# A change to a kernel

A Trainium2 kernel in raw Bass. Each change is traced through the code before it is run; then its result is given, and at the end why.

## The inputs

From the reference program:

~~~python
D_MODEL = 1024
BATCH = 1
SEQ = 256
DEPTH = 2
MIX_WIDTH = 2 * D_MODEL
RET_WIDTH = MIX_WIDTH // 4
SSD_WIDTH = MIX_WIDTH // 2
FOX_WIDTH = MIX_WIDTH // 4
RET_HEAD_DIM = 128
RET_HEADS = RET_WIDTH // RET_HEAD_DIM
SSD_HEAD_DIM = 64
SSD_HEADS = SSD_WIDTH // SSD_HEAD_DIM
SSD_GROUPS = 2
SSD_STATE = 128
CONV_K = 4
CONV_DIM = SSD_WIDTH + 2 * SSD_GROUPS * SSD_STATE
FOX_HEAD_DIM = 64
FOX_HEADS = FOX_WIDTH // FOX_HEAD_DIM
CHUNK = 128
Q_BLOCK = 128
ROPE_BASE = 10000.0
EPS = 1e-6
IN_SIZES = (RET_WIDTH, RET_WIDTH, RET_WIDTH, RET_WIDTH,
            CONV_DIM, SSD_HEADS, SSD_WIDTH,
            FOX_WIDTH, FOX_WIDTH, FOX_WIDTH, FOX_WIDTH,
            FOX_HEADS)
N_IN = sum(IN_SIZES)
IN_OFFSETS = tuple(int(v) for v in np.cumsum(IN_SIZES)[:-1])
GRID_W = 64
CTX_LEN = 256
CONV_DIM_2 = 512
CONV_K_2 = 31
MLSTM_HEADS = 4
MLSTM_DIM = 1024
MLSTM_HEAD_DIM = MLSTM_DIM // MLSTM_HEADS
MLSTM_CHUNK = 64
M_INIT = -1e30
ATTN_HEADS = 8
ATTN_KV_HEADS = 2
def setup_inputs(seed=0):
    out = dict(first_inputs(seed))
    for name, value in second_inputs(seed + 1).items():
        if name != "x":
            out[name + "_2"] = value
    return out
def setup_inputs(seed=0):
    import zlib
    import numpy as np
    out = dict(_drawn_inputs(seed))
    spreads = {}
    factors = {'norm_g': 5.324,
     'conv_b': 6.723,
     'd_skip': 9.439,
     'ssd_norm_g': 8.0,
     'b_forget': 3.666,
     'norm1_w_2': 7.552,
     'norm2_w_2': 6.51,
     'branch_gate_b_2': 8.0,
     'conv_dw_b_2': 8.0,
     'conv_ln_w_2': 8.0,
     'conv_ln_b_2': 8.0,
     'mlstm_norm_w_2': 8.0,
     'q_norm_w_2': 8.0,
     'k_norm_w_2': 8.0,
     'ffn_conv_b_2': 7.051}
    for name, (base, spread) in spreads.items():
        noise = np.random.default_rng([zlib.crc32(name.encode()), seed]).standard_normal(out[name].shape)
        drawn = base * np.exp(spread * noise) if base else spread * noise
        out[name] = jnp.asarray(drawn.astype(out[name].dtype))
    for name, factor in factors.items():
        out[name] = (out[name] * factor).astype(out[name].dtype)
    return out
~~~

## The kernel

This version passes the check below. Parts that the changes do not touch are left out, as marked.

~~~python
from contextlib import ExitStack
import numpy as np
import concourse.bass as bass
from concourse import mybir
F32 = mybir.dt.float32
F32R = mybir.dt.float32r
I32 = mybir.dt.int32
ALU = mybir.AluOpType
ACT = mybir.ActivationFunctionType
AX_X = mybir.AxisListType.X
P = 128
D = 1024
KT = D // P
SEQ = 256
# ... lines 15 to 26 left out
CONV_K, CONV_T = 4, 12
# ... lines 28 to 34 left out
TT = CTX + SEQ
DW_K, DW_T = 31, 4
M_HEADS, M_DH = 4, 256
A_HEADS, A_KV, A_DH = 8, 2, 64
# ... lines 39 to 41 left out
SSD_GATES = (("z", 0), ("rg", 0), ("z", 1), ("rg", 1), ("z", 2), ("fg", 0), ("z", 3), ("fg", 1))
# ... lines 43 to 54 left out
def shape_constants():
# ... lines 56 to 63 left out
    for name, half in (("rota", 64), ("rotb", 32)):
# ... lines 65 to 92 left out
    low = (p[:, None] <= p[None, :])
# ... lines 94 to 144 left out
def conditioning_slots():
    slots = {(blk, l): [("ada", blk, l, s) for s in range(12 * blk)] for blk in (1, 2) for l in range(DEPTH)}
    first = slots[1, 0][4:8] + slots[1, 0][0:4]
# ... lines 148 to 161 left out
    late = slots[2, 1]
# ... lines 163 to 168 left out
def weight_slots(w):
# ... lines 170 to 173 left out
    first, hosts = conditioning_slots()
# ... lines 175 to 181 left out
    for name, parts in main:
# ... lines 183 to 185 left out
def main_slots(w):
# ... lines 187 to 194 left out
    def head_rows(l, s):
        half = w["w_attn_out_2"].shape[1] // A_KV
# ... lines 197 to 208 left out
        for half in range(2):
            for s in range(4):
                yield ("wo", 1, l, s, half), out_rows(l, s, half)
    for l in range(DEPTH):
# ... lines 213 to 226 left out
        for b, (name, nk) in enumerate((("w_conv_out_2", 4), ("w_attn_out_2", 4), ("w_mlstm_out_2", 8))):
            gate = (0, 2, 1)[b]
# ... lines 229 to 242 left out
SPLIT_BUFS = 4
# ... lines 244 to 264 left out
RING, RING_OPEN = 5, 3
# ... lines 266 to 268 left out
def ring_places(names):
    kept = {name: l for l in range(DEPTH) for name in kept_slots(l)}
    order, last = list(range(RING)), [None] * RING
    places, prior, ahead_of_kept = [], [], {}
# ... lines 273 to 280 left out
        last[r] = name
# ... lines 282 to 292 left out
    def step(self, *names):
        self.n += 1
        for name in names:
            self.found[name] = (self.key, self.n)
        return self.sems[self.key], 1
    def wait_ge(self, sem, value):
        if self.seen.get(id(sem), 0) < value:
            self.eng.wait_ge(sem, value)
            self.seen[id(sem)] = value
def program(nc, w, out, known):
# ... lines 303 to 305 left out
    with ctx:
# ... lines 307 to 326 left out
        w_high = sb("w_high", [P, SPLIT_BUFS, KT, P], F32R)
# ... lines 328 to 345 left out
        MIXED_AT, ROW_PARTS_AT = 15152, 23088
        V1_AT, RETP_AT = 4864, 25344
        CACC_AT, MQ_AT, MK_AT, AQ_AT, MO_AT, EM_AT = 2304, 4352, 8448, 16768, 18816, 24960
        MV_AT, PB_AT, FREE_AT = 12544, 20864, 19584
# ... lines 350 to 352 left out
        mixed_low = under([P, 16, SEQ], MIXED_AT)
# ... lines 354 to 357 left out
        h_high = {"one": one_high, "mix": under([P, KT, TT], MV_AT), "gate": under([P, KT, TT], PB_AT), "up": under([P, KT, TT], FREE_AT),
# ... lines 359 to 371 left out
        arena = sb("arena", [P, N_ARENA])
# ... lines 373 to 399 left out
        A = Carve()
# ... lines 401 to 410 left out
        xconv = A(CONV_T, SEQ)
        fv = A(2, 512)
        fgs = A(4, SEQ)
        A.at += -A.at % 16
        assert A.at == MIXED_AT
        mixed = A(16, SEQ)
# ... lines 417 to 444 left out
        def mixed_high(t):
            return ssd_highs[t // 4][:, t % 4, :] if t < KT else one_high[:, t - KT, :]
# ... lines 447 to 521 left out
        split_halves = [(name, j) for name, _ in slots if split_part(name) for j in range(1 if name[0] == "mg" else 2)]
        half_no = {half: n for n, half in enumerate(split_halves)}
# ... lines 524 to 531 left out
        def half_raw(n):
            (name, j), (nk, columns) = split_halves[n], half_size(n)
# ... lines 534 to 536 left out
        def half_high(n):
            nk, columns = half_size(n)
            if columns == 2 * P:
                return w_high[:, n % SPLIT_BUFS, :, :].rearrange("p a b -> p (a b)").rearrange("p (k n) -> p k n", n=columns)
            return w_high[:, n % SPLIT_BUFS, 0:nk, 0:columns]
        def half_low(n):
            (name, j), (nk, columns) = split_halves[n], half_size(n)
            place = ring_low[:, place_of[slot_of[name]], :].rearrange("p (k n) -> p k n", k=KT)
            if columns == 2 * P:
                return place[:, j * nk:(j + 1) * nk, :]
            return place[:, 0:nk, j * P:j * P + columns]
# ... lines 548 to 552 left out
        def when(name):
            if known is None:
                return sems["pe"], 0
            key, value = known[name]
            return sems[key], value
        @block.sync
        def _(sync):
# ... lines 560 to 566 left out
            def load_slot(n):
                name, parts = slots[n]
                if prior_of[n] is not None and prior_of[n][0] == "kept":
                    kept_l = prior_of[n][1]
                    sp.wait_ge(*when(("h_high", "gate", kept_l, KT - 1)))
                    sp.wait_ge(*when(("used", ("bg", kept_l, 0, GATES_WHOLE - 1))))
                elif prior_of[n] is not None:
                    sp.wait_ge(*when(("used", prior_of[n])))
                for nk, c0, nn, src, *place in parts:
                    k0, p0, p1 = (place + [0, 0, P][len(place):])[0:3]
                    load(f"ring{place_of[n]}", slot_view(name)[p0:p1, k0:k0 + nk, c0:c0 + nn], src, ("slot", name))
# ... lines 578 to 589 left out
            for n in range(first_main + 1, len(slots)):
                if slots[n][0] == ("wo", 1, DEPTH - 1, 3, 1):
# ... lines 592 to 608 left out
        def _(tensor):
# ... lines 610 to 613 left out
            def unit(name, banks=None):
# ... lines 615 to 617 left out
                if bank_owner[b] is not None:
# ... lines 619 to 622 left out
            def take(name):
                pe.wait_ge(*when(("slot", name)))
                return slot_view(name)
            def mm(o, a, b, first=True, last=True):
                return tensor.matmul(o, a, b, start=first, stop=last)
            def strip(o, wt, j, rhs, nk=KT, first=True, last=True, k0=0):
# ... lines 629 to 635 stand in the diff
                parts = parts or phase
# ... lines 637 to 651 stand in the diff
                    pe.wait_ge(*when(("h_low",) + parts + (k0 + k,)))
                    i = mm(o, half_high(n)[:, k, :], low[:, k0 + k, lo:end], False, last and k == nk - 1)
                return i
            pe.wait_ge(*when("cst"))
            def group_sum(u, x, n, t, of=KT):
# ... lines 657 to 679 left out
            def first_layer(l):
                u = unit(("ssq1", l))
                for t in range(KT):
                    pe.wait_ge(*when(("sq1", l, t)))
                    i = group_sum(u, (xconv if l else h1)[:, t, :], SEQ, t)
# ... lines 685 to 688 left out
                def project_half(part, s, j, banks=None):
# ... lines 690 to 694 left out
                    i = split_strip(u, name, j, 0, one_low, end=SEQ)
# ... lines 696 to 712 left out
                def project_values(s, tiles):
                    name = ("rv", l, s)
                    if tiles[0] == 0:
# ... lines 716 to 718 left out
                    for k in tiles:
# ... lines 720 to 722 left out
                    if tiles[-1] == KT - 1:
# ... lines 724 to 774 left out
                for b in range(2):
                    for half in range(2):
                        u = unit(("xst", l, b, half))
                        for t in range(4):
                            pe.wait_ge(*when(("xconv", l, half * 4 + t)))
                            i = tensor.transpose(u[:, t * P:(t + 1) * P], xconv[:, half * 4 + t, b * P:(b + 1) * P], ident)
                        i.then_inc(*pe.step(("full", ("xst", l, b, half))))
                for g in range(SSD_GROUPS):
                    u = unit(("cb", l, g))
                    pe.wait_ge(*when(("xconv", l, 8 + g)))
                    pe.wait_ge(*when(("xconv", l, 10 + g)))
                    mm(u[:, 0:SEQ], xconv[:, 8 + g, 0:P], xconv[:, 10 + g, :])
                    mm(u[:, SEQ:CAUSAL], xconv[:, 8 + g, P:SEQ], xconv[:, 10 + g, P:SEQ]).then_inc(*pe.step(("full", ("cb", l, g))))
# ... lines 788 to 809 left out
                def ssd_step(t):
                    project_half(*SSD_GATES[t], 0, GATE_BANKS)
                    for h in (2 * t + 3, 2 * t + 4):
                        if h < SSD_HEADS:
                            ssd_decay(h)
                        if h == 2 * t + 3:
                            if t == KT - 1:
                                fox_scores(0)
                            project_half(*SSD_GATES[t], 1, GATE_BANKS)
# ... lines 819 to 839 left out
                    tensor.transpose(u[:, SEQ:CAUSAL], s[:, SEQ:CAUSAL], ident).then_inc(*pe.step(("full", ("foxt", l, h))))
# ... lines 841 to 852 left out
                def stats():
                    u = unit(("stats", l), FOXO_BANKS)
                    w = SEQ // 4
                    for h in range(RET_HEADS):
                        pe.wait_ge(*when(("retsq", l, h // 2)))
                        group_sum(u[:, h * w:(h + 1) * w], k1[:, h, :], SEQ, 0, 1)
                    for t in range(KT):
                        pe.wait_ge(*when(("usq", l, t)))
                        i = group_sum(u[:, RET_HEADS * w:(RET_HEADS + 1) * w], xconv[:, t, :], SEQ, t)
                    i.then_inc(*pe.step(("full", ("stats", l))))
# ... lines 863 to 867 left out
                    i.then_inc(*pe.step(("full", name)))
                for t in range(KT):
                    ssd_step(t)
                def project_out(s, half, j):
                    name = ("wo", 1, l, s, half)
                    if j == 0:
# ... lines 874 to 880 stand in the diff
                    if h % 2 == 0 and 0 < h < FOX_HEADS - 2:
                        fox_scores(h + 2)
                    if h % 2 == 0 and h:
# ... lines 884 to 891 stand in the diff
                        spread(("retr", l, h - 5), 2 * (h - 5), 2)
                fox_values(FOX_HEADS - 2)
                for s in range(4):
                    for j in range(2):
                        if l == DEPTH - 1 and s == 3:
                            (context_spread if j else context_sums)()
# ... lines 898 to 908 left out
            def result_sums():
                u, ug = unit("ssqf", (5,)), unit("ssqg", (6,))
                for t in range(KT):
                    pe.wait_ge(*when(("sqf", t)))
                    i = group_sum(u, xconv[:, t, :], SEQ, t)
# ... lines 914 to 922 left out
            def second_layer(l):
# ... lines 924 to 937 left out
                def keys(e, tiles):
                    c = slice(e * CTX, e * CTX + SEQ)
                    for k in tiles:
# ... lines 941 to 944 left out
                def values(e, tiles):
                    for k in tiles:
# ... lines 947 to 967 left out
                def project_slot(part, s, lo, branch=()):
                    name = (part, l) + branch + (s,)
                    take(name)
                    for j in range(2):
                        strip_name = (part, l) + branch + (2 * s + j,)
                        u = unit(strip_name)
                        i = split_strip(u[:, lo:TT], name, j, lo)
# ... lines 975 to 978 left out
                def project_values(n, banks=tuple(range(8))):
# ... lines 980 to 987 left out
                    for k in range(KT):
                        pe.wait_ge(*when(("h_high", "back", l, k)))
                        pe.wait_ge(*when(("w_high", halves[k])))
# ... lines 991 to 994 left out
                    for k in range(KT):
                        pe.wait_ge(*when(("w_low", halves[k])))
# ... lines 997 to 1100 left out
                for n in range(len(jobs)):
                    todo = quarters(n, len(jobs))
                    first = 1 if n else len(todo)
# ... lines 1104 to 1297 left out
        def bank(name):
            return ps[:, units[name], :]
        def full(name):
            return ("full", name)
        def read(name):
            return ("read", name)
        @block.scalar
        def _(scalar):
# ... lines 1306 to 1310 left out
            scalar.activation(c_row[:, 0, :], c_row[:, 0, :], ACT.Silu).then_inc(*a.step(("silu", 0)))
            def high_parts(phase, n):
                while split_next[0] <= min(n, last_half[phase]):
                    m = split_next[0]
                    split_next[0] += 1
                    a.wait_ge(*when(("slot", split_halves[m][0])))
                    if m >= SPLIT_BUFS:
                        a.wait_ge(*when(("used_half", m - SPLIT_BUFS)))
                    scalar.activation(half_high(m), half_raw(m), ACT.Copy).then_inc(*a.step(("w_high", m)))
# ... lines 1320 to 1322 left out
            def first_layer(l):
# ... lines 1324 to 1330 left out
                for t in range(KT):
                    a.wait_ge(*when(("x1", l - 1, t) if l else "x_in"))
                    scalar.activation((xconv if l else h1)[:, t, :], xT[:, t, :], ACT.Square).then_inc(*a.step(("sq1", l, t)))
# ... lines 1334 to 1344 left out
                for s in range(2):
# ... lines 1346 to 1348 left out
                    scalar.activation(v1[:, :, s * 256:(s + 1) * 256], bank(("rv", l, s)).rearrange("p (a b) -> p a b", a=2), ACT.Copy).then_inc(*a.step(("v1", l, s), read(("rv", l, s))))
# ... lines 1350 to 1364 left out
                for s in range(2):
                    high_parts(one, half_no[("xbc", l, 0), s])
                    a.wait_ge(*when(full(("fv", l, s))))
                    scalar.activation(fv[:, :, s * 256:(s + 1) * 256], bank(("fv", l, s)).rearrange("p (a b) -> p a b", a=2), ACT.Copy).then_inc(*a.step(("fv", l, s), read(("fv", l, s))))
                def convolved(*tiles):
                    for t in tiles:
                        a.wait_ge(*when(("conv", l, t)))
                        scalar.activation(xconv[:, t, :], xconv[:, t, :], ACT.Silu, bias=col(g1, "conv_b")[:, t:t + 1]).then_inc(*a.step(("xconv", l, t)))
                a.wait_ge(*when("zeros"))
                for s in range(6):
                    high_parts(one, half_no[("xbc", l, s), 1] + 2)
# ... lines 1376 to 1380 left out
                    scalar.activation(xpad[:, 2 * s:2 * s + 2, CONV_K - 1:], bank(("xbc", l, s)).rearrange("p (a b) -> p a b", a=2), ACT.Copy).then_inc(*a.step(("xpad", l, s), read(("xbc", l, s))))
                    convolved(*CONVOLVED.get(("xbc", s), ()))
                for part, dst, scale in (("rq", q1, 1.0), ("rk", k1, RET_DH ** -0.5)):
                    for s in range(2):
                        high_parts(one, half_no[(part, l, s), 1] + 2)
                        a.wait_ge(*when(full((part, l, s))))
                        if l:
                            a.wait_ge(*when(("retn", l - 1, 1)))
                            a.wait_ge(*when(("full", ("stats", l - 1))))
                        scalar.activation(dst[:, 2 * s:2 * s + 2, :].rearrange("p a b -> p (a b)"), bank((part, l, s)), ACT.Copy, scale=scale).then_inc(*a.step(("raw" + part[1], l, s), read((part, l, s))))
                        convolved(*CONVOLVED.get((part, s), ()))
                for s in range(2):
                    high_parts(one, half_no[("fq", l, s), 1] + 2)
                    a.wait_ge(*when(full(("fq", l, s))))
                    scalar.activation(fqT[:, 2 * s:2 * s + 2, :], bank(("fq", l, s)).rearrange("p (a b) -> p a b", a=2), ACT.Copy, scale=FOX_DH ** -0.5).then_inc(*a.step(("fq", l, s), read(("fq", l, s))))
                convolved(*CONVOLVED["fq", 1])
                if l == 0:
                    a.wait_ge(*when("c_rows"))
                    scalar.activation(c_row[:, 1:3, :], c_row[:, 1:3, :], ACT.Silu).then_inc(*a.step(("silu", 1), ("silu", 2)))
                for s in range(2):
                    high_parts(one, half_no[("fk", l, s), 1] + 2)
                    a.wait_ge(*when(full(("fk", l, s))))
                    scalar.activation(fkT[:, 2 * s:2 * s + 2, :], bank(("fk", l, s)).rearrange("p (a b) -> p a b", a=2), ACT.Copy).then_inc(*a.step(("fk", l, s), read(("fk", l, s))))
                for b in range(2):
                    for half in range(2):
                        a.wait_ge(*when(full(("xst", l, b, half))))
                        a.wait_ge(*when(("roped", l, "k", 1)))
                        scalar.activation(xs_tok[:, b, half * 512:(half + 1) * 512], bank(("xst", l, b, half)), ACT.Copy).then_inc(*a.step(("xst", l, b, half), read(("xst", l, b, half))))
                for i2 in range(2):
                    a.wait_ge(*when(("reto", l, i2)))
                    scalar.activation(k1[:, 2 * i2:2 * i2 + 2, :], q1[:, 2 * i2:2 * i2 + 2, :], ACT.Square).then_inc(*a.step(("retsq", l, i2)))
                def gate_highs(part, s):
                    high_parts(one, half_no[(part, l, s), 1] + 2)
                def gate(part, s):
                    dst = {"z": zs, "rg": rgs, "fg": fgs}[part]
                    a.wait_ge(*when(full((part, l, s))))
                    scalar.activation(dst[:, 2 * s:2 * s + 2, :].rearrange("p a b -> p (a b)"), bank((part, l, s)), ACT.Silu).then_inc(*a.step((part, l, s), read((part, l, s))))
                def ssd_exp(h):
                    a.wait_ge(*when(("ssdd", l, h)))
# ... lines 1420 to 1428 stand in the diff
                    ssd_exp(2 * t + 2)
                    ssd_exp(2 * t + 3)
                    gate_highs(*SSD_GATES[t])
                    if t % 2 == 0:
                        for n in range(max(t - 1, 0), t + 1):
                            gate(*SSD_GATES[n])
                    if t > 1:
                        u_done(t - 2)
                def fox_exps(h):
                    hb = h % 2
                    a.wait_ge(*when(("foxm", l, h)))
                    s = fox_s[:, hb, :]
# ... lines 1441 to 1453 stand in the diff
                        scalar.activation(mixed_high(t), mixed[:, t, :], ACT.Copy).then_inc(*a.step(("h_high", "wo1", l, t)))
                for h in range(FOX_HEADS):
                    if h + 1 < FOX_HEADS:
                        fox_exps(h + 1)
                    a.wait_ge(*when(full(("foxt", l, h))))
                    if h >= 2:
                        a.wait_ge(*when(("foxv", l, h - 2)))
                    scalar.activation(fox_pT[:, h % 2, :], bank(("foxt", l, h))[:, 0:CAUSAL], ACT.Copy).then_inc(*a.step(("foxpT", l, h), read(("foxt", l, h))))
                    high_parts(mixing, half_no[("wo", 1, l, 0, 0), 0] + h + 2)
                    if h == 3:
                        a.wait_ge(*when(full(("ssdr", l))))
                        scalar.activation(rms1, bank(("ssdr", l))[:, 0:SEQ], ACT.Copy).then_inc(*a.step(("ssdr", l), read(("ssdr", l))))
                    if h == 1:
                        a.wait_ge(*when(full(("stats", l))))
                        u = bank(("stats", l))
                        ret, ssd = rstd[:, 0:RET_HEADS, :].rearrange("p a b -> p (a b)"), rstd[:, RET_HEADS, :]
                        scalar.activation(ret, u[:, 0:SEQ], ACT.Sqrt, scale=1.0 / RET_DH, bias=eps).then_inc(*a.step())
                        scalar.activation(ssd, u[:, SEQ:SEQ + SEQ // 4], ACT.Sqrt, scale=1.0 / D, bias=eps).then_inc(*a.step(("rstd_root", l), read(("stats", l))))
                    if h == 4:
# ... lines 1473 to 1478 stand in the diff
                        mixed_highs(15)
                high_parts(mixing, last_half[mixing])
            for l in range(DEPTH):
                first_layer(l)
            def modulate(l, i2, e, tiles):
                c0, st = ((0, 1), (CTX, 0))[e]
                a.wait_ge(*when(("gain2", l, i2)))
                for t in tiles:
# ... lines 1487 to 1489 left out
            def result_squares(tiles):
                for t in tiles:
                    a.wait_ge(*when(("x1", DEPTH - 1, t)))
                    scalar.activation(xconv[:, t, :], xT[:, t, :], ACT.Square).then_inc(*a.step(("sqf", t)))
                    scalar.activation(x_gained[:, t, :], xT[:, t, :], ACT.Square, scale=col("p0", "final_g")[:, t:t + 1]).then_inc(*a.step(("sqg", t)))
# ... lines 1495 to 1497 left out
            for t in range(KT):
                scalar.activation(ctx_sq[:, t, :], xcT[:, t, 0:CTX], ACT.Square).then_inc(*a.step(("sqc", t)))
# ... lines 1500 to 1509 left out
            def second_layer(l):
# ... lines 1511 to 1513 left out
                def square(i2, t, c0, c1, added, name):
                    a.wait_ge(*when(added))
                    scalar.activation(normed(l, i2)[:, t, c0:c1], xcT[:, t, c0:c1], ACT.Square).then_inc(*a.step(name))
# ... lines 1517 to 1535 left out
                def norm(i2, lo, streams):
                    if not lo:
# ... lines 1538 to 1541 left out
                        high_parts(*((("mix", l), half_no[("cug", l, 0), 1]) if i2 == 0 else (("up", l), half_no[("upg", l, 0), 1])))
# ... lines 1543 to 1553 left out
                    high_parts(*((("mix", l), half_no[("cug", l, 0), 1]) if i2 == 0 else (("up", l), half_no[("upg", l, 0), 1])))
                norm(0, 0, [(CTX, 0), (0, 1)])
                a.wait_ge(*when(full(("ak", l))))
                scalar.activation(ak, bank(("ak", l)), ACT.Copy).then_inc(*a.step(("akraw", l), read(("ak", l))))
                a.wait_ge(*when(full(("av", l))))
                scalar.activation(av.rearrange("p a b -> p (a b)"), bank(("av", l)), ACT.Copy).then_inc(*a.step(("av", l), read(("av", l))))
                mix = ("mix", l)
                for s in range(2):
                    for j in range(2):
                        t = 2 * s + j
                        high_parts(mix, half_no[("cug", l, s), j] + 2)
# ... lines 1565 to 1570 left out
                high_parts(mix, half_no[("mg", l), 0] + 2)
                a.wait_ge(*when(full(("mgraw", l))))
                scalar.activation(g_raw, bank(("mgraw", l))[0:16, :], ACT.Copy).then_inc(*a.step(("g_raw", l), read(("mgraw", l))))
                def keys(t):
                    high_parts(mix, half_no[("mk", l, t // 2), t % 2] + 2)
                    a.wait_ge(*when(full(("mk", l, t))))
                    scalar.activation(mk[:, t, :], bank(("mk", l, t)), ACT.Copy, scale=M_DH ** -0.5).then_inc(*a.step(("mk", l, t), read(("mk", l, t))))
# ... lines 1578 to 1593 left out
                for t in range(4):
                    high_parts(mix, half_no[("aq", l, t // 2), t % 2] + 2)
                    a.wait_ge(*when(full(("aq", l, t))))
                    scalar.activation(aq[:, t, lo:TT], bank(("aq", l, t))[:, lo:TT], ACT.Copy).then_inc(*a.step(("aqraw", l, t), read(("aq", l, t))))
                a.wait_ge(*when(("aqraw", l, 3)))
                a.wait_ge(*when(("glu", l, DW_T - 1)))
                scalar.activation(qk_sq(0), ak, ACT.Square).then_inc(*a.step(("aksq", l)))
                for t in range(4):
                    scalar.activation(qk_sq(t + 1)[:, lo:TT], aq[:, t, lo:TT], ACT.Square).then_inc(*a.step(("aqsq", l, t)))
                for t in range(KT):
                    high_parts(("back", l), half_no[("mq", l, t // 2), t % 2] + 2)
                    a.wait_ge(*when(full(("mq", l, t))))
                    scalar.activation(mq[:, t, lo:TT], bank(("mq", l, t))[:, lo:TT], ACT.Copy).then_inc(*a.step(("mq", l, t), read(("mq", l, t))))
# ... lines 1607 to 1611 left out
                    if t >= 4:
                        for name in ahead_of_kept[l]:
                            a.wait_ge(*when(("used", name)))
                        for k in range(2 * t - 8, 2 * t - 6):
                            a.wait_ge(*when(("h_high", "mix", l, k)))
                            scalar.activation(h_keep[:, k, :], h_high["mix"][:, k, :].bitcast(F32), ACT.Copy).then_inc(*a.step(("h_high", "back", l, k)))
                high_parts(("back", l), half_no[("mv", l, 1), 0])
                def values(quarter):
                    s, b2, b = quarter // 4, quarter // 2 % 2, quarter % 2
                    if b:
                        a.wait_ge(*when(full(("mv", l, s, b2))))
                        scalar.activation(mv[:, 2 * b2:2 * b2 + 2, s, 0:M_DH], bank(("mv", l, s, b2)).rearrange("p (a b) -> p a b", a=2), ACT.Copy).then_inc(*a.step(("mv", l, s, b2), read(("mv", l, s, b2))))
# ... lines 1624 to 1639 left out
                def turned(n):
                    h, c0, nk = jobs[n]
                    for b in range(2):
# ... lines 1643 to 1645 left out
                        scalar.activation(att_pT[:, n % 4, 0:nk // P, b * P:(b + 1) * P], bank(("attt", l, n, b))[:, 0:nk].rearrange("p (a b) -> p a b", b=P), ACT.Copy).then_inc(*a.step(("attpT", l, n, b), read(("attt", l, n, b))))
                exps(0)
                for n in range(len(jobs)):
# ... lines 1649 to 1651 left out
                    first = 1 if n else len(todo)
# ... lines 1653 to 1659 left out
                def squares(hd):
# ... lines 1661 to 1663 left out
                    for t in range(lo // P, 4):
                        x = (em, rr[:, 1, :])[t // 2][:, t % 2 * M_DH:(t % 2 + 1) * M_DH]
                        scalar.activation(x, m_tok(hd, t), ACT.Square, accum_out=m_sq[:, t, hd:hd + 1]).then_inc(*a.step(("mhsq", l, hd)))
# ... lines 1667 to 1685 left out
                for hd in range(M_HEADS):
                    for t in range(lo // P, 4):
                        scalar.activation(m_tok(hd, t), m_tok(hd, t), ACT.Copy, scale=m_sq[:, t, hd:hd + 1]).then_inc(*a.step(("mhs", l, hd)))
                    if hd == 1:
                        high_parts(("back", l), half_no[("bg", l, 0, 1), 1])
                for t in range(DW_T):
                    a.wait_ge(*when(("mhs", l, M_HEADS - 1)))
                    a.wait_ge(*when(("lnc", l, t)))
                    scalar.activation(mv_sq[:, t, lo:TT], cacc[:, t, lo:TT], ACT.Square).then_inc(*a.step(("lnsq", l, t)))
                def branch_gate(n):
                    b, t = n // KT, n % KT
                    gate = (0, 2, 1)[b]
# ... lines 1698 to 1701 left out
                    scalar.activation(sgt[:, n // 2 % 2, n % 2, lo:TT], bank(("bg", l, b, t))[:, lo:TT], ACT.Sigmoid, bias=col(g2, "branch_gate_b_2")[:, gate * KT + t:gate * KT + t + 1]).then_inc(*a.step(("bgs", l, b, t), read(("bg", l, b, t))))
# ... lines 1703 to 1705 left out
                for t in range(DW_T):
                    a.wait_ge(*when(("lnn", l, t)))
                    scalar.activation(cacc[:, t, lo:TT], cacc[:, t, lo:TT], ACT.Silu, scale=col(g2, "conv_ln_w_2")[:, t:t + 1], bias=col(g2, "conv_ln_b_2")[:, t:t + 1]).then_inc(*a.step(("ln", l, t)))
# ... lines 1709 to 1716 left out
                def gates(s):
                    for j in range(2):
# ... lines 1719 to 1721 left out
                        scalar.activation(o, o, ACT.Silu, bias=col(f"p2d_{l}", "ffn_conv_b_2")[:, FT + t:FT + t + 1]).then_inc(*a.step(("ugs", l, t)))
                for s in range(11):
                    for part, name in enumerate(("upa", "upg")):
                        for j in range(2):
# ... lines 1726 to 1733 left out
                            scalar.activation(o, bank((name, l, t))[:, lo:TT].rearrange("p (a b) -> p a b", b=SEQ), ACT.Copy).then_inc(*a.step(("upad", l, s, part, j), read((name, l, t))))
# ... lines 1735 to 1741 left out
        def _(gpsimd):
            p = Steps(gpsimd, "pool", sems, found)
            def back_lows(l):
                first = half_no[("mv", l, 0), 0]
                for n in range(first, last_half["back", l] + 1):
                    if l and split_halves[n][0][0] == "mo" and split_halves[n][1]:
                        continue
                    p.wait_ge(*when(("w_high", n)))
                    nk = half_size(n)[0] // 2
                    for part in (slice(0, nk), slice(nk, 2 * nk)):
                        gpsimd.tensor_tensor(half_low(n)[:, part, :], half_raw(n)[:, part, :], half_high(n)[:, part, :].bitcast(F32), ALU.subtract).then_inc(*p.step(("w_low", n)))
                    if n == first + 1:
                        p.wait_ge(*when(full(("mq", l, KT - 1))))
                        p.wait_ge(*when(("h_high", "back", l, KT - 1)))
# ... lines 1756 to 1759 left out
        def _(vector):
# ... lines 1761 to 1783 left out
            def ada_tile(slot, j):
# ... lines 1785 to 1790 left out
                for stream in streams:
                    v.wait_ge(*when(("silu", stream)))
                    last = stream == streams[-1]
# ... lines 1794 to 1798 left out
                    vector.tensor_tensor_reduce(out=place if last else ada_dot[:, :], in0=place, in1=c_row[:, stream, :], scale=1.0, scalar=bias[:, t:t + 1], op0=ALU.mult, op1=ALU.add, accum_out=o).then_inc(*v.step(*([("mod", blk, l, t), ("used", slot)] if last else [dotted[-1]])))
            def ada_tiles(host, j):
                for slot in ada_hosts.get(host, ()):
                    ada_tile(slot, j)
            def first_layer(l):
# ... lines 1804 to 1828 left out
                def weights_low(part, s, halves=(0, 1)):
                    for j in halves:
# ... lines 1831 to 1836 left out
                        v.wait_ge(*when(("w_high", n)))
                        vector.tensor_tensor(half_low(n), half_raw(n), half_high(n).bitcast(F32), ALU.subtract).then_inc(*v.step(("w_low", n)))
                for t in range(KT):
                    v.wait_ge(*when(("h1", l, t)))
                    vector.tensor_copy(one_high[:, t, :], h1[:, t, :]).then_inc(*v.step(("h_high", "one", l, t)))
# ... lines 1842 to 1878 left out
                for t in range(KT):
                    v.wait_ge(*when(("h_high", "one", l, t)))
# ... lines 1881 to 1915 left out
                def conv(t):
                    v.wait_ge(*when(("xpad", l, t // 2)))
                    if l:
                        v.wait_ge(*when(full(("stats", l - 1))))
                    for k in range(CONV_K):
                        wk = col(g1, "conv_w")[:, k * CONV_T + t:k * CONV_T + t + 1]
                        x = xpad[:, t, k:k + SEQ]
                        last = (("conv", l, t),) if k == CONV_K - 1 else ()
                        if k == 0:
                            vector.tensor_scalar(xconv[:, t, :], x, wk, None, ALU.mult, ALU.bypass).then_inc(*v.step(("cv", l, t, k)))
                        else:
                            v.wait_ge(*when(("cv", l, t, k - 1)))
                            vector.scalar_tensor_tensor(out=xconv[:, t, :], in0=x, scalar=wk, in1=xconv[:, t, :], op0=ALU.mult, op1=ALU.add).then_inc(*v.step(("cv", l, t, k), *last))
# ... lines 1929 to 1942 left out
                weights_low(*SSD_GATES[0])
# ... lines 1944 to 1967 left out
                def ssd_out(t):
                    v.wait_ge(*when(full(("ssdy", l, t))))
                    v.wait_ge(*when(("xconv", l, t)))
                    v.wait_ge(*when(("z", l, t // 2)))
                    y = xconv[:, t, :]
                    vector.scalar_tensor_tensor(out=y, in0=y, scalar=dskip[:, l, t:t + 1], in1=bank(("ssdy", l, t))[:, 0:SEQ], op0=ALU.mult, op1=ALU.add).then_inc(*v.step(("y", l, t), read(("ssdy", l, t))))
                    v.wait_ge(*when(("y", l, t)))
                    vector.tensor_tensor(mixed[:, t, :], zs[:, t, :], y, ALU.mult).then_inc(*v.step(("u", l, t)))
                def ssd_low(t):
                    v.wait_ge(*when(("h_high", "wo1", l, t)))
                    vector.scalar_tensor_tensor(out=mixed_low[:, t, :], in0=mixed[:, t, :], scalar=col(g1, "ssd_norm_g")[:, t:t + 1], in1=mixed_high(t).bitcast(F32), op0=ALU.mult, op1=ALU.subtract).then_inc(*v.step(("h_low", "wo1", l, t)))
                ssd_exponent(0)
                ssd_exponent(1)
                def fox_logits(h):
                    hb = h % 2
                    v.wait_ge(*when(full(("foxs", l, h))))
                    if h >= 2:
                        v.wait_ge(*when(full(("foxt", l, h - 2))))
                    u, s, bar = bank(("foxs", l, h)), fox_s[:, hb, :], b1c[:, (RET_HEADS + 1) * CAUSAL:]
                    vector.scalar_tensor_tensor(out=s[:, 0:P], in0=u[:, 0:P], scalar=fcol[:, 0, h:h + 1], in1=bar[:, 0:P], op0=ALU.add, op1=ALU.add).then_inc(*v.step())
                    vector.scalar_tensor_tensor(out=s[:, P:CAUSAL], in0=u[:, P:CAUSAL], scalar=fcol[:, 1, h:h + 1], in1=bar[:, P:CAUSAL], op0=ALU.add, op1=ALU.add).then_inc(*v.step(("foxl", l, h), read(("foxs", l, h))))
                    v.wait_ge(*when(("foxl", l, h)))
                    vector.tensor_reduce(fox_nm[:, hb, 0:1], s[:, 0:P], AX_X, ALU.max, negate=True).then_inc(*v.step())
                    vector.tensor_reduce(fox_nm[:, hb, 1:2], s[:, P:CAUSAL], AX_X, ALU.max, negate=True).then_inc(*v.step(("foxm", l, h)))
# ... lines 1992 to 1999 left out
                for t in range(KT):
# ... lines 2001 to 2004 left out
                    if t + 1 < KT:
                        weights_low(*SSD_GATES[t + 1])
                    else:
                        fox_logits(0)
                    if t:
                        ssd_out(t - 1)
# ... lines 2011 to 2018 stand in the diff
                    vector.tensor_tensor(mixed[:, 12 + t, :], bank(("foxo", l, t))[:, 0:SEQ], fgs[:, t, :], ALU.mult).then_inc(*v.step(("mixed", l, 12 + t), read(("foxo", l, t))))
                def mixed_lows(*tiles):
                    for t in tiles:
                        v.wait_ge(*when(("h_high", "wo1", l, t)))
                        vector.tensor_tensor(mixed_low[:, t, :], mixed[:, t, :], mixed_high(t).bitcast(F32), ALU.subtract).then_inc(*v.step(("h_low", "wo1", l, t)))
                def ret_mix(i2):
                    v.wait_ge(*when(full(("retr", l, i2))))
                    v.wait_ge(*when(("rg", l, i2)))
                    o = q1[:, 2 * i2:2 * i2 + 2, :].rearrange("p a b -> p (a b)")
                    vector.tensor_tensor(o, o, bank(("retr", l, i2)), ALU.mult).then_inc(*v.step(("retn", l, i2), read(("retr", l, i2))))
# ... lines 2029 to 2039 stand in the diff
                    if half == 0:
                        v.wait_ge(*when(("ssdr", l)))
                        v.wait_ge(*when(full(("stats", l))))
                    for j in range(2):
                        t = 2 * s + j
                        u, x, gate = bank(("wo1", l, s, half))[:, j * SEQ:(j + 1) * SEQ], xT[:, t, :], mod1[:, l, 16 + t:17 + t]
                        last = [read(("wo1", l, s, half))] if j else []
                        if half:
                            v.wait_ge(*when(("x1", l, t, 0)))
                            vector.scalar_tensor_tensor(out=x, in0=u, scalar=gate, in1=x, op0=ALU.mult, op1=ALU.add).then_inc(*v.step(("x1", l, t), *last))
                        else:
                            vector.scalar_tensor_tensor(out=xconv[:, t, :], in0=u, scalar=gate, in1=rms1, op0=ALU.mult, op1=ALU.mult).then_inc(*v.step(("wo1_ssd", l, t), *last))
# ... lines 2052 to 2060 stand in the diff
                            fox_logits(h + 1)
                        fox_prob(h)
                    weights_low_out(h + 1)
                    if h == 2:
                        v.wait_ge(*when(("rstd_root", l)))
                        vector.reciprocal(rstd, rstd).then_inc(*v.step(("rstd_col", l)))
                    if h in (3, 5, 7):
                        fox_out(h // 2 - 1)
                    if h in (5, 7):
                        mixed_lows(12 + h // 2 - 2)
                    if h in (4, 6):
# ... lines 2072 to 2081 stand in the diff
                if l + 1 < DEPTH:
                    v.wait_ge(*when(("foxpT", l, FOX_HEADS - 1)))
                    v.wait_ge(*when(full(("foxo", l, 3))))
                    vector.memset(xpad[:, :, 0:CONV_K - 1], 0.0).then_inc(*v.step(("pads", l + 1)))
                for s in range(4):
                    for n in range(max(11, 10 + 2 * s), min(12 + 2 * s, 16)):
                        weights_low_out(n)
# ... lines 2089 to 2098 left out
            def context_norm(tiles):
                if tiles[0] == 0:
# ... lines 2101 to 2104 left out
                    v.wait_ge(*when(full(("fg", DEPTH - 1, 1))))
                else:
                    v.wait_ge(*when(("used", ("wo", 1, DEPTH - 1, 3, 1))))
                for t in tiles:
                    vector.tensor_tensor(hT[:, t, 0:CTX], xcT[:, t, 0:CTX], bank("nbc")[:, 0:CTX], ALU.mult).then_inc(*v.step(("xn2", 0, 0, t, 0), *([read("nbc")] if t == KT - 1 else [])))
            def half_norm(l, i2, add):
# ... lines 2111 to 2114 left out
                def scale(e, tiles):
                    c = slice(e * CTX, e * CTX + SEQ)
                    v.wait_ge(*when(full(("nb", l, i2, e))))
                    for t in tiles:
# ... lines 2119 to 2144 left out
            def second_layer(l):
# ... lines 2146 to 2176 left out
                def split_high(phase, ready, lo):
                    for t in range(KT):
                        v.wait_ge(*when(ready + (t,)))
                        vector.tensor_copy(high_parts_of(phase, l)[:, t, lo:TT], normed(l, phase == "up")[:, t, lo:TT]).then_inc(*v.step(("h_high", phase, l, t)))
                def split_low(phase, last_use, lo):
                    for t in range(KT):
                        v.wait_ge(*when(("av_used", l, t) if phase == "mix" else full(last_use)))
                        v.wait_ge(*when(("h_high", phase, l, t)))
                        vector.tensor_tensor(low_parts_of(phase, l)[:, t, lo:TT], normed(l, phase == "up")[:, t, lo:TT], high_parts_of(phase, l)[:, t, lo:TT].bitcast(F32), ALU.subtract).then_inc(*v.step(*[("h_low", name, l, t) for name in ([phase, "back", "gate"] if phase == "mix" else [phase])]))
                def low_part(n):
                    if n <= last_half[split_part(split_halves[n][0])]:
                        if split_halves[n][0][0] != "bg":
                            ada_tiles(*split_halves[n])
                        v.wait_ge(*when(("w_high", n)))
                        vector.tensor_tensor(half_low(n), half_raw(n), half_high(n).bitcast(F32), ALU.subtract).then_inc(*v.step(("w_low", n)))
# ... lines 2192 to 2199 left out
                first = 1 if lo else 0
                def glu(t):
                    v.wait_ge(*when(("sigg", l, t)))
                    v.wait_ge(*when(full(("cua", l, t))))
                    vector.tensor_tensor(glup[:, t, first:2, side:side + SEQ], bank(("cua", l, t))[:, lo:TT].rearrange("p (a b) -> p a b", b=SEQ), (em, dn)[t % 2][:, lo:TT].rearrange("p (a b) -> p a b", b=SEQ), ALU.mult).then_inc(*v.step(("glu", l, t), read(("cua", l, t))))
# ... lines 2205 to 2364 left out
                def m_masks(hd, d):
                    for s in range(4):
                        x = pbuf[:, d, s, s * P:(s + 1) * P]
                        v.wait_ge(*when(("mw", l, hd, d, s)))
                        if s * P >= lo:
                            vector.tensor_tensor(x, x, const("low" if d == 0 else "up"), ALU.mult).then_inc(*v.step(("mp", l, hd, d, s)))
                        else:
                            found[("mp", l, hd, d, s)] = found[("mw", l, hd, d, s)]
                def m_outs(hd, d):
                    tiles = range(lo // P, 4)
# ... lines 2375 to 2430 left out
                def branch_parts(part, x, t0, high, low):
                    v.wait_ge(*when(("lnn", l, DW_T - 1)))
                    for k in range(4):
# ... lines 2434 to 2436 left out
                        vector.tensor_copy(high[:, k, lo:TT], x[:, t, lo:TT]).then_inc(*v.step(("h_high", part, l, t)))
                        v.wait_ge(*when(("h_high", part, l, t)))
                        vector.tensor_tensor(low[:, t, lo:TT], x[:, t, lo:TT], high[:, k, lo:TT].bitcast(F32), ALU.subtract).then_inc(*v.step(("h_low", part, l, t)))
                for t in range(DW_T):
                    v.wait_ge(*when(("ln", l, t)))
                    vector.tensor_copy(mh_highs[l][0][:, t, lo:TT], cacc[:, t, lo:TT]).then_inc(*v.step(("h_high", "ln", l, t)))
                    v.wait_ge(*when(("h_high", "ln", l, t)))
# ... lines 2444 to 2448 left out
                    vector.tensor_copy(high_parts_of("gate", l)[:, t, lo:TT], h_keep[:, t, lo:TT].bitcast(F32)).then_inc(*v.step(("h_high", "gate", l, t)))
                for b in range(3):
                    for t in range(KT):
# ... lines 2452 to 2480 left out
                        if b == 2:
                            high = merged_highs[l][t // 4][:, t % 4, lo:TT]
                            v.wait_ge(*when(("merged", l, t)))
                            vector.tensor_copy(high, o).then_inc(*v.step(("h_high", "wo2", l, t)))
# ... lines 2485 to 2609 left out
~~~

## The check

Each version is built for the chip and then run in the instruction-level simulator with its race detector on. The run must end, and the outputs must be finite and agree with the reference within bounds. A version can fail by a data race, a semaphore race, a deadlock, NaN or inf, wrong values, a read of memory that it has not written, or a refusal by the build. The simulator fills memory that was never written with NaN and refuses most reads of bytes that still belong to an earlier tile.

## Change 1, to the kernel above

~~~diff
--- before.py
+++ after.py
@@ -629,7 +629,7 @@
                 for k in range(nk):
                     i = mm(o, wt[:, k, j * P:(j + 1) * P], rhs(k0 + k), first and k == 0, last and k == nk - 1)
                 return i
-            def split_strip(o, name, j, lo, low=None, k0=0, first=True, last=True, end=TT, high=None, parts=None, ahead_of_lows=None, ahead_of_last=None):
+            def split_strip(o, name, j, lo, low=None, k0=0, first=True, last=True, end=TT, high=None, parts=None, ahead_of_lows=None, ahead_of_last=None, late=0):
                 n = half_no[name, j]
                 nk = half_size(n)[0]
                 phase = split_part(name)
@@ -637,15 +637,16 @@
                 low = low_parts_of(*phase) if low is None else low
                 def high_tile(k):
                     return high_parts_of(*phase)[:, k0 + k, lo:end] if high is None else high[k][:, lo:end]
-                pe.wait_ge(*when(("w_high", n)))
-                for k in range(nk):
-                    pe.wait_ge(*when(("h_high",) + parts + (k0 + k,)))
-                    mm(o, half_high(n)[:, k, :], high_tile(k), first and k == 0, False)
-                if ahead_of_lows is not None:
-                    ahead_of_lows()
-                pe.wait_ge(*when(("w_low", n)))
-                for k in range(nk):
-                    mm(o, half_low(n)[:, k, :], high_tile(k), False, False)
+                for tiles in (range(nk - late), range(nk - late, nk)):
+                    for k in tiles:
+                        pe.wait_ge(*when(("w_high", n)))
+                        pe.wait_ge(*when(("h_high",) + parts + (k0 + k,)))
+                        mm(o, half_high(n)[:, k, :], high_tile(k), first and k == 0, False)
+                    if ahead_of_lows is not None and len(tiles) == nk:
+                        ahead_of_lows()
+                    for k in tiles:
+                        pe.wait_ge(*when(("w_low", n)))
+                        mm(o, half_low(n)[:, k, :], high_tile(k), False, False)
                 if ahead_of_last is not None:
                     ahead_of_last()
                 for k in range(nk):
@@ -874,7 +875,7 @@
                         take(name)
                         unit(("wo1", l, s, half), FOX_BANKS if half else WO_BANKS)
                     u = ps[:, units[("wo1", l, s, half)], j * SEQ:(j + 1) * SEQ]
-                    i = split_strip(u, name, j, 0, mixed_low, half * KT, end=SEQ, high=[mixed_high(half * KT + k) for k in range(KT)])
+                    i = split_strip(u, name, j, 0, mixed_low, half * KT, end=SEQ, high=[mixed_high(half * KT + k) for k in range(KT)], late=1 if (s, j) == (0, 0) else 0)
                     i.then_inc(*pe.step(("used_half", half_no[name, j]), *([("full", ("wo1", l, s, half)), ("used", name)] if j else [])))
                 for h in range(FOX_HEADS):
                     fox_turn(h)
@@ -884,8 +885,8 @@
                         fox_values(h - 2)
                     project_out(h // 2, 0, h % 2)
                     if h == 0:
+                        stats()
                         fox_scores(2)
-                        stats()
                     if h == 2:
                         spread(("ssdr", l), RET_HEADS, 1)
                     if h in (5, 6):
@@ -1420,9 +1421,9 @@
                     scalar.activation(ssd_e[:, h % 4, :], ssd_e[:, h % 4, :], ACT.Exp).then_inc(*a.step(("ssde", l, h)))
                 def u_done(t):
                     a.wait_ge(*when(("u", l, t)))
-                    scalar.activation(xconv[:, t, :], mixed[:, t, :], ACT.Square).then_inc(*a.step(("usq", l, t)))
                     a.wait_ge(*when(("retv", l, RET_HEADS - 1)))
                     scalar.activation(mixed_high(t), mixed[:, t, :], ACT.Copy, scale=col(g1, "ssd_norm_g")[:, t:t + 1]).then_inc(*a.step(("h_high", "wo1", l, t)))
+                    scalar.activation(xconv[:, t, :], mixed[:, t, :], ACT.Square).then_inc(*a.step(("usq", l, t)))
                 ssd_exp(0)
                 ssd_exp(1)
                 for t in range(KT - 1):
@@ -1441,13 +1442,13 @@
                     scalar.activation(s[:, 0:P], s[:, 0:P], ACT.Exp, bias=fox_nm[:, hb, 0:1], accum_out=fox_sum[:, hb, 0:1]).then_inc(*a.step())
                     scalar.activation(s[:, P:CAUSAL], s[:, P:CAUSAL], ACT.Exp, bias=fox_nm[:, hb, 1:2], accum_out=fox_sum[:, hb, 1:2]).then_inc(*a.step(("foxe", l, h)))
                 u_done(5)
+                gate_highs(*SSD_GATES[7])
                 fox_exps(0)
-                gate_highs(*SSD_GATES[7])
-                gate(*SSD_GATES[7])
                 u_done(6)
                 mixing = ("wo1", l)
+                high_parts(mixing, half_no[("wo", 1, l, 0, 0), 0])
+                u_done(7)
                 high_parts(mixing, half_no[("wo", 1, l, 0, 0), 1])
-                u_done(7)
                 def mixed_highs(*tiles):
                     for t in tiles:
                         a.wait_ge(*when(("mixed", l, t)))
@@ -1473,6 +1474,7 @@
                         mixed_highs(12)
                     if h == 6:
                         mixed_highs(13)
+                        gate(*SSD_GATES[7])
                     if h == 7:
                         mixed_highs(8, 9, 10, 11, 14)
                         high_parts(mixing, half_no[("wo", 1, l, 0, 1), 1])
@@ -2011,8 +2013,6 @@
                     if t > 2:
                         ssd_low(t - 3)
                 fox_prob(0)
-                ssd_low(5)
-                fox_logits(1)
                 def fox_out(t):
                     v.wait_ge(*when(full(("foxo", l, t))))
                     v.wait_ge(*when(("fg", l, t // 2)))
@@ -2029,11 +2029,14 @@
                     v.wait_ge(*when(("retn", l, i2)))
                     t = KT + 2 * i2
                     vector.tensor_tensor(mixed[:, t:t + 2, :].rearrange("p a b -> p (a b)"), o, rgs[:, 2 * i2:2 * i2 + 2, :].rearrange("p a b -> p (a b)"), ALU.mult).then_inc(*v.step(("mixed", l, t), ("mixed", l, t + 1)))
-                def weights_low_out(n):
+                def weights_low_out(n, dots_last=False):
                     n += half_no[("wo", 1, l, 0, 0), 0]
-                    ada_tiles(*split_halves[n])
+                    if not dots_last:
+                        ada_tiles(*split_halves[n])
                     v.wait_ge(*when(("w_high", n)))
                     vector.tensor_tensor(half_low(n), half_raw(n), half_high(n).bitcast(F32), ALU.subtract).then_inc(*v.step(("w_low", n)))
+                    if dots_last:
+                        ada_tiles(*split_halves[n])
                 def add_out(s, half):
                     v.wait_ge(*when(full(("wo1", l, s, half))))
                     v.wait_ge(*when(("mod", 1, l, 23)))
@@ -2052,9 +2055,10 @@
                             v.wait_ge(*when(("wo1_ssd", l, t)))
                             vector.tensor_tensor(x, x, xconv[:, t, :], ALU.add).then_inc(*v.step(("x1", l, t, 0)))
                 ssd_out(7)
-                ssd_low(6)
-                weights_low_out(0)
-                ssd_low(7)
+                weights_low_out(0, True)
+                for t in (5, 6, 7):
+                    ssd_low(t)
+                fox_logits(1)
                 for h in range(FOX_HEADS):
                     if h:
                         if h + 1 < FOX_HEADS:
@@ -2072,10 +2076,10 @@
                         add_out(h // 2 - 2, 0)
                     if h in (6, 7):
                         ret_mix(h - 6)
-                mixed_lows(8, 9, 10, 11, 14)
-                weights_low_out(9)
+                mixed_lows(8, 9, 10, 11)
                 fox_out(3)
-                mixed_lows(15)
+                mixed_lows(14, 15)
+                weights_low_out(9, True)
                 add_out(2, 0)
                 weights_low_out(10)
                 add_out(3, 0)
~~~

### Trace

1. The diff, in order.
 - `split_strip` gains `late=0`; the high-activation passes run over two tile groups. It touches the PSUM strip, `w_high`, ring_low and waits "w_high", "h_high", "w_low".
 - `project_out` passes `late=1` for (s, j) == (0, 0).
 - PE at h == 0: `stats()` now precedes `fox_scores(2)`.
 - Scalar `u_done`: the Square into xconv ("usq") now follows the `mixed_high` copy.
 - Scalar before the fox loop: `gate_highs(7)`, `fox_exps(0)`, `u_done(6)`, wo half 0, `u_done(7)`, wo half 1; `gate(*SSD_GATES[7])` moves to h == 6.
 - Vector: `ssd_low(5)` and `fox_logits(1)` move behind `ssd_out(7)` and `weights_low_out(0, True)`; `ssd_low(5..7)` run there.
 - `weights_low_out` gains `dots_last`.
 - Vector tail: `mixed_lows(8..11)`, `fox_out(3)`, `mixed_lows(14, 15)`, `weights_low_out(9, True)`.

2. `split_strip`, late=0, nk=8: the groups are range(8) and range(8, 8). The first has length 8, so `ahead_of_lows` runs once; the second is empty and its length 0 is not nk. Order equals the old one. With nk=4 the same holds.

3. late=1: k 0..6 high, k 0..6 low weights, then k=7 high and low weights, then the low activations. Only k == 0 carries start; every later product has start False. The Trainium skill's PSUM page says a matmul without `first_mm` adds where the bit is set, so reordering inside one open group keeps the sum. Could another start hit the same bank in between? `ahead_of_lows` is not passed here, so nothing comes between. `i` is still the last matmul of the final loop. The moved "w_high" and "w_low" waits are each met before the first use, and `wait_ge` drops repeats by value.

4. Can the PE reach that strip's end? It needs h_high 0..7, w_low of half 0 and h_low 0..7. Scalar: `u_done(6)` waits on u 6, written by `ssd_out(6)` at vector t=7. Then wo half 0 is made, and `u_done(7)` waits on u 7 from `ssd_out(7)`. Vector: `fox_prob(0)`, `ssd_out(7)`, half 0's low part (needs w_high half 0, which comes before `u_done(7)`), then lows 5, 6, 7. `ssd_out(7)` needs z slot 3, which is SSD_GATES[6]; the scalar loop at t=6 runs gates 5 and 6. No cycle.

5. Does `fox_prob(0)` block? `fox_exps(0)` waits on foxm 0 from `fox_logits(0)` at vector t=7, which waits on scores issued in `ssd_step(7)`. Scalar reaches it after `u_done(5)`, whose u 5 comes at vector t=6. `gate_highs(7)` ahead of it is capped by `last_half`, and the t=6 call with +2 already covered fg slot 1's second half. It adds nothing that waits.

6. `fox_logits(1)` now follows `ssd_low(7)`. Scalar's `fox_exps(1)` is the first item in the h=0 turn, after `u_done(7)` and wo half 1. Half 1 waits on its slot and a buffer four halves older, which is a gate half already issued by PE. So foxm 1 arrives. `fox_scores` is called for even heads 0, 2, 4, 6, so each call covers a pair; `fox_scores(2)` may wait for foxs 0 and 1 to be read, and neither read waits on wo1 output. `stats()` waits on retsq and usq 0..7, all before scalar's loop.

7. Is the Square safe in its later place? It overwrites xconv[:, t, :], last read by vector's product that increments "u". The "u" wait still precedes it. Readers of the squares wait on "usq" in `stats`. `add_out` rewrites xconv only after full "stats", and `conv` of the next layer waits for that too. Nothing printed takes h_high as a sign that the Square finished.

8. The removed early gate carried scalar's wait on full fg slot 1. Does something lose its order? `mixed_high(12)` writes one_high at scalar h == 4, after full foxt 4; PE increments that after the fg strips, so one_high is free. Half 0 of wo is now made and subtracted without the fg wait. Its `w_high` buffer has "used_half" of m - 4. Its ring place was loaded only after "used" of the prior slot, and ring_low uses the same place number, so that order reaches the subtraction through "slot" and "w_high". This closes.

9. The late gate: fgs tiles 2 and 3 are read by `fox_out(2)` and `fox_out(3)`. `fox_out(t)` runs at vector h = 3, 5, 7 for t = 0, 1, 2, and waits on ("fg", l, t // 2). So the first need is vector h=7. Scalar h == 6 first does `mixed_highs(13)`, needing `fox_out(1)` from vector h=5. Then the gate runs. Vector h=6 needs w_high of half 7, made at scalar h=5. No cycle there. All Exp work ends with `fox_exps(7)` at the top of h == 6, so the Silu no longer falls between Exps.

10. The PSUM bank of fg slot 1 stays owned until scalar h == 6. A later `unit` in that bank would wait for its read. If WO_BANKS held it, wo1 of s=1, opened at PE h=2, would wait on scalar h=6, which waits on foxt 6 from a later PE turn: a cycle. The bank lists are on lines left out, so this stays a possibility and not a finding.

11. `dots_last` for half 0: the dots now follow the subtraction. They work in their own ring slot and signal "mod" and "used". Could the load of wo slot 0 wait on that "used"? With five places, only a load several slots behind the dots' slot does; the exact order is on lines left out. Half 9 is (s=0, half=1, j=1): its w_high comes at scalar h == 7, and PE needs its low part only after the fox loop.

12. Vector tail: `mixed_lows(8..11)` waits on highs from scalar h == 7, fed by `ret_mix` at vector h = 6, 7. `fox_out(3)` waits on PE's `fox_values(6)`, which follows `project_out(3, 0, 1)`, fed by half 7. Tile 15's high follows on scalar, then lows 14 and 15. PE's second-half strips take h_low 8..15 after that. It runs through.

13. Weighing: every printed wait closes, and the values are the same products summed in another order. The riskiest new access is the late read of fg slot 1's bank; on its data side the ("fg", l, 1) wait in `fox_out` closes it. Its bank hold could produce a deadlock only through an unseen bank list. The forecast is a pass, with a deadlock as the main rival.

Verdict before the run: it passes the check (chance of passing: 71 in 100).

### Result

The version failed with a data race.

~~~text
RaceCondition: Single-core race (core 0)
WRITE(parts_4_15152) without proper synchronization with prior op READ(arena) which is Activation instruction #140, but this WRITE is only synchronized with Activation instructions through #139.
Prior Instruction I-15395 : ACT Activation out=[dt.float32@arena_set+11044:[[27040, 128], [1, 256]]] in=[dt.float32@arena_set+16176:[[27040, 128], [1, 256]], 0, 1, 0] func=ActivationFunctionType.Square  update:S[act_steps]++1
Current Instruction I-18311 : DVE TensorScalarPtr wait:S[act_steps]>=139 out=[dt.float32r@parts_4_15152_set+1024:[[4096, 128], [1, 256]]] in=[dt.float32@arena_set+16176:[[27040, 128], [1, 256]], dt.float32@cols_set+224:[[1408, 128], [1, 1]], dt.float32@parts_4_25344_set:[[1024, 128], [1, 256]]] op0=AluOpType.mult reverse0=False op1=AluOpType.subtract reverse1=False apply_transpose=False is_tensor_scalar_addr=False is_scalar_tensor_tensor=True is_tensor_tensor_scan=False negate_second_output=False  update:S[dve_steps]++1
~~~

## Trying a fix

The message says that the vector write to `parts_4_15152` at +1024 waits for `act_steps` 139, while Activation #140, a Square, still reads `arena` at 16176. `mixed_low` is laid at MIXED_AT, 15152, so both are tile 4: 15152 + 4 * 256 = 16176. `ssd_low(t)` overwrites `mixed[:, t, :]` in place and waits only for "h_high". Before the change, the Square in `u_done` stepped ahead of that copy, so its wait covered both. With the Square moved behind the copy, "h_high" is step 139 and "usq" step 140. Step 7 checked the Square's output but not its input. The repair must order the low part after the Square. A "usq" wait in `ssd_low` does so for all eight tiles and keeps the copy first. `mixed_lows` serves tiles without a Square and needs nothing.

~~~diff
--- before.py
+++ after.py
@@ -1977,4 +1977,5 @@
                     vector.tensor_tensor(mixed[:, t, :], zs[:, t, :], y, ALU.mult).then_inc(*v.step(("u", l, t)))
                 def ssd_low(t):
+                    v.wait_ge(*when(("usq", l, t)))
                     v.wait_ge(*when(("h_high", "wo1", l, t)))
                     vector.scalar_tensor_tensor(out=mixed_low[:, t, :], in0=mixed[:, t, :], scalar=col(g1, "ssd_norm_g")[:, t:t + 1], in1=mixed_high(t).bitcast(F32), op0=ALU.mult, op1=ALU.subtract).then_inc(*v.step(("h_low", "wo1", l, t)))
~~~

The "usq" step directly follows "h_high" in `u_done`, so the new wait covers both reads of `mixed` and the written high part. No scalar wait stands between the two, so it adds no cycle. The remaining risk is a fault that the race hid: fg slot 1 holds its bank until scalar h == 6, and the bank lists are left out. The printed waits close, so a pass is likelier than that deadlock. Chance of passing: 77 in 100.

The patched version deadlocked.

~~~text
DeadlockException: Deadlock detected!
simulate(): machine quiescent with 65 timeline(s) still parked — deadlock:
  core 0 I-15419: parked on DeviceAcquire { device: Engine { engine: Activation, component: WAIT_STAGE }, role: OTHER, parts: DeviceParts { mask: 65535, mode: 0 } }
  core 0 I-15419: parked on SemWait { wait: SyncWait { sync_type: semaphore, id: 102, ant_name: Some("dve_steps"), wait_mode: sem_ge_imm, wait_value: Some(307), wait_reg: None }, receive_overhead_ns: 8 }
  core 0 I-15420: parked on DeviceAcquire { device: Engine { engine: Activation, component: WAIT_STAGE }, role: OTHER, parts: DeviceParts { mask: 65535, mode: 0 } }
  core 0 I-15422: parked on DeviceAcquire { device: Engine { engine: Activation, component: WAIT_STAGE }, role: OTHER, parts: DeviceParts { mask: 65535, mode: 0 } }
[cut]
~~~

### A second try, on top of the first

The first fault is gone: the race no longer shows, and a deadlock that it hid does. The message, cut after four entries, parks Activation I-15419 on `dve_steps` 307. Counting from the Square I-15395 over the printed calls, this is likely the first Exp of `fox_exps(2)`, which waits for foxm 2. `fox_logits(2)` needs foxs 2 from `fox_scores(2)`, behind `project_out(0, 0, 0)` and `stats()` in PE's turn 0. A `unit` there likely waits for fg slot 1's bank, as step 10 feared, but already in turn 0. Its only read is `gate(*SSD_GATES[7])`, moved to h == 6, behind the parked Exp. The repair here is to read the bank before the loop. Placing it after half 1's high part keeps the `mixed_high` copies and both high parts first.

~~~diff
--- before.py
+++ after.py
@@ -1450,4 +1450,5 @@
                 u_done(7)
                 high_parts(mixing, half_no[("wo", 1, l, 0, 0), 1])
+                gate(*SSD_GATES[7])
                 def mixed_highs(*tiles):
                     for t in tiles:
@@ -1475,5 +1476,4 @@
                     if h == 6:
                         mixed_highs(13)
-                        gate(*SSD_GATES[7])
                     if h == 7:
                         mixed_highs(8, 9, 10, 11, 14)
~~~

The gate waits only for full fg slot 1, which PE issues in `ssd_step(7)`, before any turn of the fox loop; its read then frees the bank for turn 0. `fox_out(2)` and `fox_out(3)` find the gate earlier than before. The rival is `stats()` ahead of `fox_scores(2)`: if both shared a bank, the scalar read at h == 1 would come after `fox_exps(2)` and the cycle would stay. The separate list `FOXO_BANKS` makes that less likely. Chance of passing: 77 in 100.

The patched version passed the check.

The patched version passed, though it was not run on a chip. The run bears out that the late gate held up the fox loop. Which `unit` waited for its bank stays a guess at the left-out bank lists. The first try's "The printed waits close" did not hold: a printed wait of scalar, likely the one for foxm 2, stayed open. The patch cures both faults: it gives up the gate's place at h == 6, so the Silu again falls between Exps, and each `ssd_low` now waits for the Square. The two hunks of the second try belong together, as one move.

## Why change 1 failed

A wait on another engine's steps by itself covers that engine's reads and writes only up to the step that it names. Before the change the Square stepped ahead of the `mixed_high` copy, so the one wait in `ssd_low` covered both readers of `mixed`. The rule comes from the message and the code. The Trainium skill's architecture overview calls unsynchronised concurrent access to the same memory a real hazard, so a chip is exposed too: a late read would spoil the sums behind `stats()`. Whether the Square would actually lose the race is not run.

The second fault has its own rule: a bank's read must not stand behind a wait that depends, even through another engine, on work that PE issues after the `unit` that needs that bank. Before the change the gate ran ahead of the fox loop, which kept that order. The bank lists are left out, so the `unit` that waited is likely one in PE's turn 0, up to and including that of foxs 2.

The trace in hindsight. Step 7 went wrong. It says "Nothing printed takes h_high as a sign that the Square finished", but `ssd_low` did exactly that. The step examined only the Square's output, `xconv`, and assumed that its input `mixed[:, t, :]` stayed unchanged. Step 4 visited lows 5, 6 and 7 without asking what they overwrite.

Hand counting would have separated the tiles: lows 5 and 6 run behind `weights_low_out(0, True)`, whose w_high step follows `u_done(6)`, so their Squares are covered. Tile 4 is not, and tile 7 likely is not either, since half 0 is made before `u_done(7)`; its failure is not run.

Step 10 named the second danger, a bank held until the late gate, but only as a possibility and for a strip at PE h=2. The first try deadlocked, and moving the gate ahead of the loop let the patched version pass. Step 9's "No cycle there" followed the gate's data and not its bank, and step 13's "every printed wait closes" and its forecast of a pass fall; the forecast's main rival, a deadlock, was real but stood behind the race.

To carry over. When two instructions on one engine swap order, check every wait on the one that now comes first: by itself it no longer covers the other's reads and writes, so look for a waiter that overwrites what the other reads, or that reads or overwrites what the other writes, including through an overlaid buffer such as `mixed_low` on `mixed`, and for another wait that may still cover it. When a read of a PSUM bank moves later, check also which later `unit` needs that bank, and whether the read waits, directly or through another engine, for work that PE issues behind it.
